# A change to a kernel

A Trainium2 kernel in raw Bass. Each change is traced through the code before it is run; then its result is given, and at the end why.

## The inputs

From the reference program:

~~~python
D_MODEL = 1024
BATCH = 1
SEQ = 512
DEPTH = 2
GRID_W = 64
CTX_LEN = 256
HEAD_DIM = 64
NA_HEADS = 4
NA_WIN_R = 8
NA_WIN_C = 16
NA_QCB = 16
NA_BAND = 32
FNET_GROUPS = 4
FNET_GROUP_DIM = 64
SWA_HEADS = 4
SWA_KV_HEADS = 2
SWA_WINDOW = 128
SWA_BLOCK = 128
HGRN_HEADS = 4
HGRN_DK = 64
HGRN_DV = 64
HGRN_CHUNK = 64
ROPE_THETA = 10000.0
EPS = 1e-6
W_A = NA_HEADS * HEAD_DIM
W_B = FNET_GROUPS * FNET_GROUP_DIM
W_C = SWA_HEADS * HEAD_DIM
W_C_KV = SWA_KV_HEADS * HEAD_DIM
W_DK = HGRN_HEADS * HGRN_DK
W_DV = HGRN_HEADS * HGRN_DV
D_MIX = W_A + W_B + W_C + W_DV
IN_SPLITS = (W_A, W_A, W_A, W_B, W_C, W_C_KV, W_C_KV, W_DK, W_DK, W_DK, W_DV, W_DV)
D_IN = sum(IN_SPLITS)
D_FF = -(-8 * D_MODEL // (3 * 256)) * 256
kernel_name = "hybrid_natten_fnet_swa_hgrn2_dit"
F32 = jnp.float32
_drawn_inputs = setup_inputs
def setup_inputs(seed: int = 0) -> dict:
    key = jax.random.key(seed)
    ks = jax.random.split(key, 20)
    nrm = lambda k, shape, s: jax.random.normal(k, shape, F32) * s
    return {
        'x': nrm(ks[0], (BATCH, SEQ, D_MODEL), 1.0),
        'c': nrm(ks[1], (BATCH, D_MODEL), 1.0),
        'ctx': nrm(ks[2], (BATCH, CTX_LEN, D_MODEL), 1.0),
        'c_ctx': nrm(ks[3], (D_MODEL,), 1.0),
        'w_ada': nrm(ks[4], (DEPTH, D_MODEL, 6 * D_MODEL), 0.5 * D_MODEL ** -0.5),
        'b_ada': nrm(ks[5], (DEPTH, 6 * D_MODEL), 0.02),
        'g_pre_mix': 1.0 + nrm(ks[6], (DEPTH, D_MODEL), 0.1),
        'g_post_mix': 1.0 + nrm(ks[7], (DEPTH, D_MODEL), 0.1),
        'g_pre_ffn': 1.0 + nrm(ks[8], (DEPTH, D_MODEL), 0.1),
        'g_post_ffn': 1.0 + nrm(ks[9], (DEPTH, D_MODEL), 0.1),
        'w_in': nrm(ks[10], (DEPTH, D_MODEL, D_IN), D_MODEL ** -0.5),
        'w_out': nrm(ks[11], (DEPTH, D_MIX, D_MODEL), D_MIX ** -0.5),
        'na_rpb': nrm(ks[12], (DEPTH, NA_HEADS, 2 * NA_WIN_R - 1, 2 * NA_WIN_C - 1), 0.2),
        'w_fnet': nrm(ks[13], (DEPTH, W_B, W_B), W_B ** -0.5),
        'swa_sink': nrm(ks[14], (DEPTH, SWA_HEADS), 1.0),
        'hgrn_lb_logits': nrm(ks[15], (2, DEPTH, W_DK), 1.0),
        'hgrn_norm_g': 1.0 + nrm(ks[16], (DEPTH, W_DV), 0.1),
        'w_ffn_in': nrm(ks[17], (DEPTH, D_MODEL, 2 * D_FF), D_MODEL ** -0.5),
        'w_ffn_out': nrm(ks[18], (DEPTH, D_FF, D_MODEL), D_FF ** -0.5),
    }
def setup_inputs(seed=0):
    import zlib
    import numpy as np
    out = dict(_drawn_inputs(seed))
    spreads = {}
    factors = {'na_rpb': 8.0, 'swa_sink': 8.0, 'hgrn_lb_logits': 3.341}
    for name, (base, spread) in spreads.items():
        noise = np.random.default_rng([zlib.crc32(name.encode()), seed]).standard_normal(out[name].shape)
        drawn = base * np.exp(spread * noise) if base else spread * noise
        out[name] = __import__('jax').numpy.asarray(drawn.astype(out[name].dtype))
    for name, factor in factors.items():
        out[name] = (out[name] * factor).astype(out[name].dtype)
    return out
~~~

## The kernel

This version passes the check below. Parts that the changes do not touch are left out, as marked.

~~~python
from contextlib import ExitStack
import numpy as np
import concourse.bass as bass
from concourse import mybir
from concourse.alu_op_type import AluOpType as ALU
ACT = mybir.ActivationFunctionType
AX_X = mybir.AxisListType.X
F32 = mybir.dt.float32
F32R = mybir.dt.float32r
U8 = mybir.dt.uint8
P = 128
D = 1024
NC = D // P
LAT, CTX = 512, 256
TOK = LAT + CTX
# ... lines 16 to 23 left out
N_PROJ, N_PROJ_CTX = 22, 12
ADA_ORDER = tuple(range(12)) + tuple(range(16, 40)) + tuple(range(12, 16))
PROJ_ORDER = (tuple(range(FF, QA)) + tuple(range(QD, N_PROJ)) + tuple(range(FF)) + tuple(range(QS, QD))
              + tuple(range(QA, QS)))
N_ALONE = 8
PAIRS_ALONE, PAIRS_BETWEEN, QUARTERS_AT = 8, 4, 12
FFN_CHUNKS = (8, 8, 6)
RING = 3
N_OUT = NC
# ... lines 33 to 38 stand in the diff
BAND = 32
BAND0 = (0, 8, 24, 32)
LEVELS = 7
ROOT_TABLES = "natural_log_exp_and_others"
KEYS = 640
STREAMS = ((0, LAT, 0), (LAT, TOK, 1))
# ... lines 45 to 48 left out
def tile_counts(layer):
    g = layer * 49
    at = {"proj": g}
# ... lines 52 to 54 left out
    for p, kc in enumerate(FFN_CHUNKS):
# ... lines 56 to 65 left out
STEP_AT = (0, 7, 10, 14, 16, 19) + tuple(19 + 3 * n for n in range(1, 13)) + \
    (57, 58, 60, 61, 63, 64, 66, 67, 70, 72, 75, 77) + (80, 84, 86, 88, 90, 93, 96)
N_STEPS = len(STEP_AT)
def steps_after(l):
    w = [block_width(l, blk) for blk in PROJ_ORDER[N_ALONE:]]
    total, past, given = NC * sum(w), 0, 0
    table = [[0] * NC for _ in PROJ_ORDER]
# ... lines 73 to 92 left out
def hybrid_kernel(nc, xT, cvec, wstream, adaT, badaT, gT, rpb, wf, sink, lbT, hgT, dftL, dftC, dftD, rotm,
                  rope, swamask, namask, lvmask, sqc, out):
    with ExitStack() as ctx:
        def sem(name):
            return ctx.enter_context(nc.semaphore(name))
# ... lines 98 to 102 left out
        def at(name, shape, dt, base, off=0):
            return nc.alloc_sbuf_tensor_at(name, shape, dt, offset=base + off)
        CH = TOK * 4
        r_x, r_h, r_big, r_f = region(NC * CH), region(2 * NC * CH), region(N_PROJ * CH), region(NC * CH)
        r_w, r_ada, r_cb = region(3 * 2 * D * 4), region(2 * D * 4), region(2 * D * 4)
# ... lines 108 to 110 left out
        h_hi = at("h_hi", [P, NC, TOK], F32R, r_h)
        h_lo = at("h_lo", [P, NC, TOK], F32R, r_h, NC * CH)
# ... lines 113 to 116 left out
        sq = at("sq", [P, 2, TOK], F32, r_big, 16 * CH)
        tmp = at("tmp", [P, 2, TOK], F32, r_big, 18 * CH)
        lnms = at("lnms", [P, TOK], F32, r_big, 20 * CH)
        rstd = at("rstd", [P, TOK], F32, r_big, 21 * CH)
        f_t = at("f_t", [P, NC, TOK], F32, r_f)
        raw = at("raw", [P, RING, D], F32, r_w)
        w_lo = at("w_lo", [P, RING, NC, P], F32R, r_w)
# ... lines 124 to 129 stand in the diff
            n = int(np.prod(shape[1:])) * (4 if dt == F32 else 1)
            small_top[0] += (n + 31) // 32 * 32
            assert small_top[0] <= 5700
            return at(name, shape, dt, r_sm, small_top[0] - (n + 31) // 32 * 32)
        consts = small("consts", [P, 3, P])
# ... lines 135 to 140 stand in the diff
        col_sc = small("col_sc", [P, NC, 2])
        col_gs = small("col_gs", [P, NC, 2])
        col_gg = small("col_gg", [P, NC, 2])
        eps_c = small("eps_c", [P, 1])
        sinks = small("sinks", [P, DEPTH, 4])
        sink8 = small("sink8", [P, DEPTH, 4])
        lbc = small("lbc", [P, 2, DEPTH, 2])
        lb = small("lb", [P, 2, 2])
        lb1 = small("lb1", [P, 2, 2])
        lbt = small("lbt", [P, 2, 2, 2])
        hgain = small("hgain", [P, DEPTH, 2])
        mx = small("mx", [P, 2, 2])
        nb = small("nb", [P, 3, 2])
        sums = small("sums", [P, 3, 2])
        rinv = small("rinv", [P, 3, 2])
        hmask = small("hmask", [P, LEVELS - 1, HD], U8)
        ident64 = small("ident64", [P, HD])
# ... lines 158 to 164 left out
        s_sb = at("s_sb", [P, 3, 2, 656], F32, r_h)
        pt_sb = at("pt_sb", [P, 2, 2 * KEYS], F32, r_h, 15744)
        na_b = at("na_b", [P, 9, 256], F32, u_at, FF * CH + 8704)
        na_v = at("na_v", [P, 2, 2, 256], F32, r_f, 2 * CH + 2048)
        na_r = at("na_r", [P, 2, 1024], F32, u_at, FF * CH)
        na_m = at("na_m", [P, 4, BAND], F32, u_at, FF * CH + 8192)
        na_q = at("na_q", [P, 2, 2, P], F32, r_f, 4 * CH)
        na_vs = at("na_vs", [P, 2, 2, 256], F32, r_f, 4 * CH + 2048)
        na_vc = at("na_vc", [P, 2, 256], F32, r_f, 2 * CH)
        sw_m = at("sw_m", [P, 3, 640], F32, r_h, 25984)
# ... lines 175 to 180 left out
        hk_l = pair("hk", lambda l: [P, 2, TOK], lambda p: (r_x, 2 * p * CH), lambda p: (r_f, 2 * p * CH))
        ha_l = pair("ha", lambda l: [P, 2, TOK], lambda p: (r_x, (4 + 2 * p) * CH), lambda p: (r_f, (4 + 2 * p) * CH))
        hq_l = pair("hq", lambda l: [P, 2, (TOK, LAT)[l]], lambda p: (r_f, 2 * p * CH), lambda p: (r_cb, 4096 * p))
        hs_l = pair("hs", lambda l: [P, (TOK, LAT)[l]], lambda p: (r_f, (6 + p) * CH), lambda p: (r_ada, 2048 * p))
        hd_l = pair("hd", lambda l: [P, 2, (TOK, LAT)[l] // 2], lambda p: (r_f, (4 + p) * CH),
                    lambda p: (r_ada, 4096 + 2048 * p))
        ho_l = pair("ho", lambda l: [P, (TOK, LAT)[l]], lambda p: (r_f, (4 + p) * CH), lambda p: (r_ada, 4096 + 2048 * p))
        hst_l = pair("hst", lambda l: [P, 2, 6, P], lambda p: ((r_f, 4 * CH), (u_at, QD * CH))[p],
                     lambda p: ((r_ada, 0), (u_at, QD * CH))[p])
        hkt_l = hk_l
        hms_l = [at(f"hms{l}", [P, TOK], F32, *((r_x, 4 * CH), (r_f, 4 * CH))[l]) for l in range(DEPTH)]
        hv = [at(f"hv{p}", [P, 6, P], F32, u_at, (IV + p) * CH) for p in range(2)]
        hatt = [at(f"hatt{p}", [P, 2, TOK], F32, u_at, (FF + 2 * p) * CH) for p in range(2)]
        ada_junk = at("ada_junk", [P, D], F32, u_at, UB * CH)
        hmask_f = at("hmask_f", [P, 2 * LEVELS, P], F32, r_f)
        psum = ctx.enter_context(nc.psum_tensor("psum", [P, 4096], F32))
        ps = [psum[:, 1024 * i:1024 * i + 1024] for i in range(4)]
# ... lines 198 to 200 left out
        raw_ld = [sem(f"raw_loaded{u}") for u in range(RING)]
        w_hi_done, w_lo_done = sem("w_hi_done"), sem("w_lo_done")
        blk_done = sem("block_product_done")
        bank_free = [sem(f"block_bank_free{u}") for u in range(2)]
        hid_hi_done, hid_lo_done = sem("hid_hi_done"), sem("hid_lo_done")
        ada_ld = [sem(f"ada_loaded{u}") for u in range(2)]
        ada_done, ada_copied = sem("ada_products_done"), sem("ada_copied")
# ... lines 208 to 213 stand in the diff
        sq_sum = sem("squares_summed")
        ada_0_ld = [sem(f"ada_first_loaded{k}") for k in range(ADA_FIRST)]
        ada_0_done = sem("ada_first_done")
        sq_ready, sq_used = sem("squares_ready"), sem("squares_used")
        rstd_ready = sem("rstd_ready")
        scaled = sem("scaled_ready")
        hhi_ready, hlo_ready = sem("h_hi_ready"), sem("h_lo_ready")
        x_upd, pn_m = sem("x_updated"), sem("post_norm_scaled")
        mix_done = sem("mixer_done")
        fn_ld, fn_a, fn_abe = sem("fnet_loaded"), sem("fnet_channels"), sem("fnet_channels_copied")
        fn_t, fn_te, fn_o = sem("fnet_tokens"), sem("fnet_tokens_folded"), sem("fnet_out")
        fn_s, fn_sc = sem("fnet_sine_sums"), sem("fnet_sine_sums_copied")
        at_ld, rope_ld = sem("swa_masks_loaded"), sem("rope_tables_loaded")
        na_ld = [sem(f"na_bias_loaded{u}") for u in range(2)]
        na_mask = sem("na_mask_loaded")
        na_bias, na_st = sem("na_bias_ready"), sem("na_block_staged")
        at_pre, at_pre_c = sem("attention_v_transposed"), sem("attention_v_copied")
        rope_p, rope_d = sem("rope_rotated"), sem("rope_done")
        at_s, at_m, at_n, at_p = sem("scores"), sem("score_max"), sem("score_max_negated"), sem("probs")
        at_r, at_k = sem("prob_sums_inverted"), sem("sink_column_restored")
        at_t, at_tc, at_pv = sem("probs_transposed"), sem("probs_t_copied"), sem("pv_done")
        at_q, at_o = sem("probs_scaled"), sem("attention_out_copied")
        nv_t, nv_c = sem("na_v_transposed"), sem("na_v_copied")
        hg_ld, hg_gate, hg_mc = sem("hgrn_masks_loaded"), sem("hgrn_gates"), sem("hgrn_masks_converted")
        hg_f = sem("hgrn_gates_bounded")
        def by_pair(name):
            return [sem(f"{name}{p}") for p in range(2)]
# ... lines 241 to 291 left out
        def tile_source(k):
            for l in range(DEPTH):
                b = k - 2 * TP[l]["proj"]
                if 0 <= b < N_PROJ:
                    return k - b + PROJ_ORDER[b]
            return k
        STEPS = [steps_after(l) for l in range(DEPTH)]
        def first_units(k):
            return ada_0[0][:, 2 * k:2 * k + 2] if k < 6 else ada_0[1][:, 2 * k - 12:2 * k - 10]
        @block.sync
        def _(sp):
# ... lines 303 to 314 stand in the diff
                    sp.dma_start(raw[:, k % RING], wstream[tile_source(k)]).then_inc(raw_ld[k % RING], 16)
            def bias_table(l, cb):
                if cb >= 2:
                    sp.wait_ge(na_bias, 4 * l + cb - 1)
                for rq in range(ROWS):
# ... lines 320 to 322 left out
                    sp.dma_start(dst, src).then_inc(na_ld[cb % 2], 16)
            def attention_tables(l):
                sp.wait_ge(mix_done, MIXERS * l + 1)
                sp.dma_start(sw_r[:], rotm).then_inc(rope_ld, 16)
                sp.dma_start(sw_cs[:], rope).then_inc(rope_ld, 16)
# ... lines 328 to 334 stand in the diff
                first_out = 2 * TP[l]["wout"]
                stream(first, first_out)
                attention_tables(l)
                stream(first_out, first_out + RING)
                sp.wait_ge(blk_done, first_out)
                sp.dma_start(sw_m[:], swamask).then_inc(at_ld, 16)
                for cb in range(2, 4):
                    bias_table(l, cb)
                first = first_out + RING
            stream(first, N_TILES)
            outT = out.rearrange("(c p) t -> p c t", p=P)
            for c in range(0, NC, 2):
                sp.wait_ge(x_upd, 2 * DEPTH * NC - NC + c + 2)
                sp.dma_start(outT[:, c:c + 2], x[:, c:c + 2, 0:LAT]).then_inc(s_out, 16)
            sp.wait_ge(s_out, 16 * NC // 2)
        @block.gpsimd
        def _(pool):
            def ada_loads(p0, n):
                for q in range(p0, p0 + n):
                    for u in range(2):
                        pool.wait_ge(ada_done, 4 * q + (2 * u - 1))
                        pool.dma_start(ada_w[:, u], adaT[2 * ADA_ORDER[q] + (2 * ADA_FIRST + u)]).then_inc(ada_ld[u], 16)
# ... lines 357 to 361 left out
            def squares(g0, b0, n, T):
                for b in range(b0, min(b0 + n, N_OUT - 1)):
                    pool.wait_ge(bank_free[b % 2], g0 + b // 2 + 2)
                    f = f_t[:, b, 0:T]
                    link(pool.tensor_tensor(sq[:, 1 if b == 0 else 0, 0:T], f, f, ALU.mult))
                    if b:
                        link(pool.tensor_tensor(sq[:, 1, 0:T], sq[:, 1, 0:T], sq[:, 0, 0:T], ALU.add))
                    if b == N_OUT - 2:
                        pool.sem_inc(sq_sum, 1)
# ... lines 371 to 386 stand in the diff
                if l == 0:
                    ada_loads(1, PAIRS_ALONE + PAIRS_BETWEEN - 1)
                def stage(cb):
                    if cb >= 2:
                        pool.wait_ge(at_s, unit0["na", l] + 2 * (cb - 1))
# ... lines 392 to 411 left out
                if l == 0:
                    pool.wait_ge(mix_done, 2)
                    for k in range(2):
                        half = xT.rearrange("(k c p) t -> k p c t", k=2, p=P)[k]
                        pool.dma_start(x[:, NC // 2 * k:NC // 2 * (k + 1)], half).then_inc(x_back, 16)
# ... lines 417 to 425 left out
        def _(act):
# ... lines 427 to 431 left out
            def split_hi(k):
                if k < N_TILES:
                    act.wait_ge(raw_ld[k % RING], 16 * (k // RING + 1))
                    act.activation(w_hi[:, k % RING].rearrange("p c n -> p (c n)"), raw[:, k % RING], ACT.Copy)\
                       .then_inc(w_hi_done, 1)
# ... lines 437 to 443 left out
            def project(l, b):
# ... lines 445 to 447 left out
                act.activation(as_product(u_t[:, blk, 0:T], T), product_of(ps[b % 2], T),
                               ACT.Silu if blk >= QD else ACT.Copy).then_inc(bank_free[b % 2], 1)
# ... lines 450 to 468 left out
            def recurrence(l):
                T = width[l]
                hk, hs, hd, hkt, hms = hk_l[l], hs_l[l], hd_l[l], hkt_l[l], hms_l[l]
                def stage_keys(i, p):
# ... lines 473 to 480 left out
                    act.activation(hs[p][:, 0:T].rearrange("p (n two m) -> p two n m", two=2, m=m),
                                   facing(hk[p][:], m, T // (2 * m)), ACT.Copy).then_inc(hg_s[p], 1)
# ... lines 483 to 510 left out
                for d in (1, 0):
                    for p in range(2):
                        act.wait_ge(hg_kt[p], 2 * l + 2 - d)
                        act.activation(hkt[p][:, d], ps[2 + p][:, 0:TOK], ACT.Copy).then_inc(hg_ktc[p], 1)
# ... lines 515 to 517 left out
                for p in range(2):
                    act.wait_ge(hg_o[p], l + 1)
                    act.activation(hatt[p][:, 1, 0:T], ps[2 + p][:, 0:T], ACT.Copy)
                    act.activation(hkt[p][:, 0, 0:T], ps[2 + p][:, 0:T], ACT.Square).then_inc(hg_sq[p], 1)
                    yield
                for p in range(2):
# ... lines 524 to 526 left out
                    act.sem_inc(hg_rs[p], 1)
                    yield
                for _ in range(7):
# ... lines 530 to 533 left out
            def ffn_in(g0, n, T):
                for i in range(n):
# ... lines 536 to 539 left out
                    act.activation(as_product(tmp[:, 0, 0:T], T), product_of(ps[0], T), ACT.Silu)\
# ... lines 541 to 543 left out
                    act.activation(hid_hi[:, i, 0:T], tmp[:, 1, 0:T], ACT.Copy).then_inc(hid_hi_done, 1)
            nsq, nn = [0], [0]
            def mean_square(src, T, ready):
                for c in range(NC):
                    ready(c)
                    if nsq[0] >= 2:
                        act.wait_ge(sq_used, nsq[0] - 1)
                    act.activation(sq[:, c % 2, 0:T], src[:, c, 0:T], ACT.Square).then_inc(sq_ready, 1)
                    nsq[0] += 1
                inverse_root(T)
            def inverse_root(T):
                act.wait_ge(sq_used, nsq[0])
                link(act.activation(lnms[:, 0:T], ps[2][:, 0:T], ACT.Ln, bias=eps_c[:, 0:1], scale=1.0 / D))
                act.activation(rstd[:, 0:T], lnms[:, 0:T], ACT.Exp, scale=-0.5).then_inc(rstd_ready, 1)
            def late_mean_square(T):
                act.activation(lnms[:, 0:T], f_t[:, NC - 1, 0:T], ACT.Square).then_inc(sq_ready, 1)
                nsq[0] += 1
# ... lines 561 to 566 stand in the diff
                        nn[0] += 1
                        act.activation(h_hi[:, c, lo:hi], tmp[:, c % 2, lo:hi], ACT.Identity,
                                       bias=col_sh[:, c, v:v + 1]).then_inc(hhi_ready, 1)
            def attention(l):
                tiles = attention_tiles(l)
                u0 = unit0["na", l]
                U, s_swa = 2 * len(tiles), 2 * len(attention_plan("na", l))
                k0 = sum(2 * len(attention_plan("swa", m)) for m in range(l))
                for s in range(U + 2):
                    if s >= 2:
# ... lines 577 to 581 left out
                        act.activation(pt_sb[:, v % 2, 0:2 * n], pt_ps[:, 0:2 * n], ACT.Copy).then_inc(at_tc, 1)
# ... lines 583 to 588 left out
                        for j in range(2):
                            p = s_sb[:, s % 3, j, KEYS - n:last]
                            act.activation(p, p, ACT.Exp, bias=nb[:, s % 3, j:j + 1], scale=SCALE,
                                           accum_out=sums[:, s % 3, j:j + 1]).then_inc(at_p, 1)
            for u in range(2):
                act.sem_inc(bank_free[u], 1)
# ... lines 595 to 610 stand in the diff
                    pre_norm(TOK, lambda c: act.wait_ge(x_upd, 2 * l * NC - NC + c + 1))
                projections(l)
                attention(l)
                def sine_sums(b):
                    act.wait_ge(fn_s, 2 * l + b + 1)
                    for lo, n, _, z in folded_streams(T):
                        act.activation(fn_z[b][:, z + 1:z + n // 2], ps[b][:, 512 + z + 1:512 + z + n // 2], ACT.Copy)\
                           .then_inc(fn_sc, 1)
                for j in range(T // P):
                    act.wait_ge(fn_a, sum(width[:l]) // P + j + 1)
                    act.activation(fn_ab[:, j], ps[j % 2][:, 0:512], ACT.Copy).then_inc(fn_abe, 1)
                for n, c in enumerate(MIX_ORDER):
# ... lines 623 to 625 left out
                    act.activation(h_hi[:, c, 0:T], f_t[:, c, 0:T], ACT.Copy).then_inc(hhi_ready, 1)
# ... lines 627 to 630 left out
                pre_norm(T, lambda c: act.wait_ge(x_upd, 2 * l * NC + c + 1))
                for p, kc in enumerate(FFN_CHUNKS):
# ... lines 633 to 643 left out
        def _(pe):
# ... lines 645 to 651 left out
            def side_by_side(g0, rhs_hi, rhs_lo, kc, T, ready, order):
                for u in range(2):
                    pe.wait_ge(w_lo_done, 2 * g0 + u + 1)
# ... lines 655 to 661 left out
            def product_phase(g0, n, rhs_hi, rhs_lo, kc, T, ready=None, order=range(NC)):
                if ready:
                    side_by_side(g0, rhs_hi, rhs_lo, kc, T, ready, order[:kc])
                for b in range(2 if ready else 0, 2 * n):
                    pe.wait_ge(w_lo_done, 2 * g0 + b + 1)
# ... lines 667 to 670 left out
            def projections(l, ready):
# ... lines 672 to 674 left out
                for b in range(2, N_PROJ):
                    pe.wait_ge(w_lo_done, 2 * g0 + b + 1)
# ... lines 677 to 683 left out
            nsq = [0]
            def mean_square(T):
                for c in range(NC):
                    pe.wait_ge(sq_ready, nsq[0] + 1)
                    for lo, hi, _ in STREAMS[:2 if T == TOK else 1]:
                        mm = pe.matmul(ps[2][:, lo:hi], ones, sq[:, c % 2, lo:hi], start=c == 0, stop=c == NC - 1)
                    mm.then_inc(sq_used, 1)
                    nsq[0] += 1
            late = [0]
            def late_mean_square(T):
# ... lines 694 to 698 left out
                mm.then_inc(sq_used, 1)
# ... lines 700 to 847 left out
            def recurrence(l):
# ... lines 849 to 876 left out
                for d in (1, 0):
# ... lines 878 to 887 left out
                    for p in range(2):
                        pe.wait_ge(hg_ktc[p], 2 * l + 2 - d)
                        for j, c in enumerate(ORDER[d][:5]):
                            mm = pe.matmul(ps[2 + p][:, P * j:P * j + P], hkt[p][:, d, P * c:P * c + P], hv[p][:, c],
# ... lines 892 to 894 left out
                for p in range(2):
# ... lines 896 to 898 left out
                    for c in range(T // P):
                        o = ps[2 + p][:, P * c:P * c + P]
# ... lines 901 to 911 left out
                for p in range(2):
                    pe.wait_ge(hg_sq[p], l + 1)
                    for lo, hi, _ in STREAMS[:2 if T == TOK else 1]:
                        mm = pe.matmul(ps[2 + p][:, lo:hi], blockones, hkt[p][:, 0, lo:hi], start=True, stop=True)
                    mm.then_inc(hg_ms[p], 1)
                    yield
                yield from attention_prepared(l)
            hh = [0]
            def chunks_split(parts):
# ... lines 921 to 931 stand in the diff
                attention(l)
                fourier(l)
                product_phase(tp["wout"], N_OUT // 2, h_hi, h_lo, NC, T, chunks_split(1), MIX_ORDER)
                late_mean_square(T)
                mean_square(T)
                ready = chunks_split(2 if full[l] else 1)
                for p, kc in enumerate(FFN_CHUNKS):
# ... lines 939 to 944 left out
        def _(dve):
# ... lines 946 to 950 left out
            def split_lo(k):
                if k < N_TILES:
                    dve.wait_ge(w_hi_done, k + 1)
                    dve.tensor_tensor(w_lo[:, k % RING].rearrange("p c n -> p (c n)"), raw[:, k % RING],
                                      w_hi[:, k % RING].rearrange("p c n -> p (c n)").bitcast(F32), ALU.subtract)\
                       .then_inc(w_lo_done, 1)
            def ada_quarters(q, junk):
                l, ql = (ADA_ORDER[q] + ADA_FIRST) // (N_ADA // 2), (ADA_ORDER[q] + ADA_FIRST) % (N_ADA // 2)
                dve.wait_ge(ada_copied, q + 1)
                for u in range(2):
                    dve.wait_ge(ada_ld[u], 16 * q + 16)
                    for v in range(2):
                        dve.wait_ge(ada_done, 4 * q + (2 * u + v + 1))
                        dve.tensor_tensor_reduce(junk, ada_w[:, u], c_b[:, v], 1.0, 0.0, ALU.mult, ALU.add,
# ... lines 965 to 968 left out
                dst = ada_c[l][:].rearrange("p n v -> p (n v)")[:, 4 * ql:4 * ql + 4]
                dve.tensor_copy(dst, ada_t[:].rearrange("p u v -> p (u v)")).then_inc(ada_copied, 1)
                yield
            def ada_pair(q):
                for _ in ada_quarters(q, ps[3][:]):
                    pass
# ... lines 975 to 977 left out
            def lo_phase(g0, n, ada=(0, 0), add=False, T=TOK):
                for i in range(n):
                    for u in range(2):
                        k = 2 * (g0 + i) + u
                        split_lo(k + 2)
                        if add:
                            dve.wait_ge(blk_done, k + 1)
                            dst = f_t[:, 2 * i + u, 0:T]
                            dve.tensor_tensor(as_product(dst, T), as_product(dst, T), product_of(ps[u], T), ALU.add)\
                               .then_inc(bank_free[u], 1)
                    if i < ada[1]:
                        ada_pair(i + ada[0])
            def ffn_in(g0, q0, n, T, ada):
# ... lines 991 to 1003 stand in the diff
                    if i < ada[1]:
                        ada_pair(i + ada[0])
            def cols(l, chunk0, dst):
                b = bada[:, l, chunk0:chunk0 + NC].unsqueeze(2).to_broadcast([P, NC, 2])
                link(dve.tensor_tensor(dst[:], ada_c[l][:, chunk0:chunk0 + NC], b, ALU.add))
# ... lines 1009 to 1011 left out
            def pre_norm(l, sh, sc, g, T):
                cols(l, sh, col_sh)
                cols(l, sc, col_sc)
                link(dve.scalar_tensor_tensor(col_gs[:], col_sc[:], 1.0, gain(l, g), ALU.add, ALU.mult))
                nrs[0] += 1
                dve.wait_ge(rstd_ready, nrs[0])
                st = STREAMS[:2 if T == TOK else 1]
                for c in range(NC + 1):
                    if c >= 2:
                        dve.wait_ge(hlo_ready, nlo[0])
                    if c < NC:
                        for lo, hi, v in st:
                            dve.scalar_tensor_tensor(tmp[:, c % 2, lo:hi], x[:, c, lo:hi], col_gs[:, c, v:v + 1],
                                                     rstd[:, lo:hi], ALU.mult, ALU.mult).then_inc(scaled, 1)
                    if c:
                        for lo, hi, v in st:
                            nhi[0] += 1
                            nlo[0] += 1
                            dve.wait_ge(hhi_ready, nhi[0])
                            dve.scalar_tensor_tensor(h_lo[:, c - 1, lo:hi], tmp[:, (c - 1) % 2, lo:hi],
                                                     col_sh[:, c - 1, v:v + 1], h_hi[:, c - 1, lo:hi].bitcast(F32),
                                                     ALU.add, ALU.subtract).then_inc(hlo_ready, 1)
                dve.wait_ge(hlo_ready, nlo[0])
            def post_norm(l, gt, g, T):
                cols(l, gt, col_gg)
                link(dve.tensor_tensor(col_gg[:], col_gg[:], gain(l, g), ALU.mult))
# ... lines 1038 to 1040 left out
                for c in range(NC + 1):
                    if c < NC:
                        for lo, hi, v in st:
                            dve.scalar_tensor_tensor(f_t[:, c, lo:hi], f_t[:, c, lo:hi], col_gg[:, c, v:v + 1],
                                                     rstd[:, lo:hi], ALU.mult, ALU.mult).then_inc(pn_m, 1)
# ... lines 1046 to 1063 left out
            def attention_prepared(l):
                sw_t, sw_v = sw_t_l[l], sw_v_l[l]
                dve.wait_ge(at_pre, l + 1)
                dve.tensor_copy(sw_v[:].rearrange("p j d -> p (j d)"), ps[3][:, 0:TOK]).then_inc(at_pre_c, 1)
                yield
                dve.wait_ge(rope_ld, 32 * (l + 1))
                for n, blk in enumerate((KS, QS, QS + 1)):
# ... lines 1071 to 1075 left out
                    dve.tensor_tensor(u_t[:, blk, 0:LAT], sw_t[:, 0], sw_t[:, 1], ALU.add).then_inc(rope_d, 1)
# ... lines 1077 to 1089 left out
            def attention(l):
# ... lines 1091 to 1093 left out
                def score_max(s):
# ... lines 1095 to 1115 left out
                    if kind == "na":
                        dve.tensor_scalar(nb[:, s % 3], mx[:, s % 2], -SCALE, None, ALU.mult).then_inc(at_n, 1)
                    else:
                        a = s % 2
                        dve.scalar_tensor_tensor(nb[:, s % 3], mx[:, s % 2], -SCALE, sinks[:, l, a:4 - a:3 - 2 * a],
                                                 ALU.mult, ALU.min).then_inc(at_n, 1)
                def normalise(v):
# ... lines 1123 to 1129 left out
                    for j in range(2):
                        p = s_sb[:, v % 3, j, KEYS - n:KEYS]
                        dve.tensor_scalar(p, p, rinv[:, v % 3, j:j + 1], None, ALU.mult).then_inc(at_q, 1)
# ... lines 1133 to 1164 left out
                dve.sem_inc(mix_done, 1)
            def level_masks():
                dve.wait_ge(hg_ld, 16)
                for g in range(2):
                    r, t = slice(64 * g, 64 * g + 64), slice(64 * g, 64 * g + 64)
                    dve.tensor_tensor(hmask[r], hmask_f[r, 0:LEVELS - 1, t], hmask_f[r, LEVELS:2 * LEVELS - 1, t], ALU.add)\
                       .then_inc(hg_mc, 1)
                link(dve.tensor_tensor(ident64[:], ident[:, 0:64], ident[:, 64:128], ALU.add))
                dve.wait_ge(hg_mc, 2)
            def projections(l):
# ... lines 1175 to 1182 stand in the diff
                for b in range(N_ALONE, N_PROJ):
                    for k in range(NC):
                        if l == 0 and k % 4 == 2 and 0 <= b - QUARTERS_AT < 2 * PAIRS_BETWEEN:
                            next(quarters)
                        if k == NC // 2:
                            split_lo(2 * g0 + b + 2)
                        for _ in range(STEPS[l][b][k]):
                            next(steps)
            def recurrence(l):
# ... lines 1192 to 1200 left out
                def keys_up(i, p):
# ... lines 1202 to 1204 left out
                    dve.tensor_tensor(k, k, decay_across(l, p, i, LEVEL_AT[i], nbk, False), ALU.mult).then_inc(hg_u[p], 1)
                def queries_up(i, p):
# ... lines 1207 to 1209 left out
                    dve.tensor_tensor(q, q, decay_across(l, p, i, LEVEL_AT[i], nq, True), ALU.mult).then_inc(hg_q[p], 1)
                def mask_in(i, p):
# ... lines 1212 to 1214 left out
                    dve.copy_predicated(compact(p), mask, halves(ps[2 + p])).then_inc(hg_m[p], 1)
                for p in range(2):
                    dve.wait_ge(hg_v[p], l + 1)
                    dve.tensor_copy(hv[p][:].rearrange("p c d -> p (c d)"), ps[2 + p][:, 0:TOK]).then_inc(hg_vc[p], 1)
                    dve.wait_ge(hg_gate, 2 * l + p + 1)
                    for d in range(2 if l else 0):
# ... lines 1221 to 1223 left out
                        dve.sem_inc(hg_f, 1)
                    dve.tensor_tensor(ho[p][:, 0:T], hk[p][:, 0, 0:T], hk[p][:, 1, 0:T], ALU.add).then_inc(hg_init[p], 1)
# ... lines 1226 to 1236 left out
                    dve.sem_inc(hg_t[p], 1)
# ... lines 1238 to 1252 left out
                for d in (1, 0):
                    for p in range(2):
                        yield
                    for p in range(2):
# ... lines 1257 to 1265 left out
                        dve.sem_inc(hg_st[p], 1)
# ... lines 1267 to 1269 left out
                for p in range(2):
# ... lines 1271 to 1274 left out
                    if p:
                        dve.sem_inc(mix_done, 1)
                    yield
                yield from attention_prepared(l)
            def fourier(l):
                T = width[l]
                for b in range(2):
# ... lines 1282 to 1290 left out
                    for lo, n, _, z in st:
                        cosines = ps[b][:, z:z + n // 2 + 1]
                        dve.tensor_tensor(fn_f[:, b, lo:lo + n // 2 + 1], cosines, fn_z[b][:, z:z + n // 2 + 1], ALU.add)
                        ins = dve.tensor_tensor(backwards(fn_f[:, b, lo + n // 2 + 1:lo + n]), cosines[:, 1:n // 2],
                                                fn_z[b][:, z + 1:z + n // 2], ALU.subtract)
                    ins.then_inc(fn_te, 1)
                for n in range(2):
                    dve.wait_ge(fn_o, 2 * l + n + 1)
                    ins = dve.tensor_copy(f_t[:, 2 + n, 0:T], ps[2 + n][:, 0:T])
                ins.then_inc(mix_done, 1)
            def gate_bounds():
                link(dve.tensor_scalar(sink8[:], sinks[:], 1.0 / SCALE, None, ALU.mult))
                dve.tensor_scalar(sinks[:], sinks[:], -1.0, None, ALU.mult)
                link(dve.tensor_tensor(lb[:], lbc[:, :, 0], lbc[:, :, 1], ALU.max))
                for j in range(2):
                    ins = dve.tensor_tensor(lbt[:, j], lbc[:, :, j], lb[:], ALU.subtract)
                ins.then_inc(consts_done, 1)
                dve.wait_ge(consts_done, 3)
                link(dve.tensor_tensor(lb1[:], lbt[:, 0], lbt[:, 1], ALU.add))
# ... lines 1310 to 1343 stand in the diff
                    dve.wait_ge(bank_free[u], tp["wout"] + 1)
                attention(l)
                for n, c in enumerate(MIX_ORDER):
                    if n == NC - 2:
                        fourier(l)
                    nhi[0] += 1
                    nlo[0] += 1
                    dve.wait_ge(hhi_ready, nhi[0])
                    dve.tensor_tensor(h_lo[:, c, 0:T], f_t[:, c, 0:T], h_hi[:, c, 0:T].bitcast(F32),
                                      ALU.subtract).then_inc(hlo_ready, 1)
                for i in range(N_OUT // 2):
                    for u in range(2):
                        split_lo(2 * tp["wout"] + 2 * i + u + 2)
# ... lines 1357 to 1360 left out
                pre_norm(l, SH2, SC2, G_PRE_FFN, T)
                for p, kc in enumerate(FFN_CHUNKS):
# ... lines 1363 to 1365 left out
                    lo_phase(tp["out", p], N_OUT // 2, ada=a, add=p > 0, T=T)
# ... lines 1367 to 1451 left out
~~~

## The check

Each version is built for the chip and then run in the instruction-level simulator with its race detector on. The run must end, and the outputs must be finite and agree with the reference within bounds. A version can fail by a data race, a semaphore race, a deadlock, NaN or inf, wrong values, a read of memory that it has not written, or a refusal by the build. The simulator fills memory that was never written with NaN and refuses most reads of bytes that still belong to an earlier tile.

## Change 1, to the kernel above

~~~diff
--- before.py
+++ after.py
@@ -33,6 +33,9 @@
 SH1, SC1, GT1, SH2, SC2, GT2 = (NC * i for i in range(6))
 N_ADA = 6 * NC
 ADA_FIRST = (SC1 + NC) // 2
+ON_TENSOR = (3, 5, 7, 9, 11, 13)
+ON_VECTOR = tuple(k for k in range(2 * ADA_FIRST) if k not in ON_TENSOR)
+SPLITS_AFTER = 3
 G_PRE_MIX, G_POST_MIX, G_PRE_FFN, G_POST_FFN = range(4)
 RPB_W = 64
 RPB_PAD = 16
@@ -124,6 +127,9 @@
         w_hi = at("w_hi", [P, RING, NC, P], F32R, r_w, RING * D * 4)
         ada_0 = [at("ada_0a", [P, 12, D], F32, r_big), at("ada_0b", [P, 4, D], F32, r_f)]
         ada_w = at("ada_w", [P, 2, D], F32, r_ada)
+        ada_0j = at("ada_0j", [P, D], F32, r_h)
+        c_row = at("c_row", [P, P], F32, r_f, 4 * D * 4)
+        ada_0t = at("ada_0t", [P, 2, D], F32, r_f, 4 * D * 4)
         c_b = at("c_b", [P, 2, D], F32, r_cb)
         small_top = [0]
         def small(name, shape, dt=F32):
@@ -135,6 +141,7 @@
         ones, ident, blockones = consts[:, 0], consts[:, 1], consts[:, 2]
         ada_c = [small(f"ada_c{l}", [P, N_ADA, 2]) for l in range(DEPTH)]
         ada_t = small("ada_t", [P, 2, 2])
+        c_col = small("c_col", [P, 2, NC])
         bada = small("bada", [P, DEPTH, N_ADA])
         gcol = small("gcol", [P, DEPTH, 4, NC])
         col_sh = small("col_sh", [P, NC, 2])
@@ -208,6 +215,10 @@
         x_back = sem("x_loaded_again")
         x_ld = [sem(f"x_loaded{k}") for k in range(2)]
         s_in, s_cin, s_cb = sem("inputs_loaded"), sem("c_loaded"), sem("c_activated")
+        s_sqc, s_colb = sem("squares_loaded"), sem("c_columns_activated")
+        s_row0, s_col, s_colt = sem("c_rows_cleared"), sem("c_rows_loaded"), sem("c_rows_turned")
+        x_sq, x_sum, x_sums = sem("x_squares_ready"), sem("x_square_added"), sem("x_squares_summed")
+        ada_0_t, ada_0_tc, ada_0_m = sem("ada_first_turned"), sem("ada_first_turned_copied"), sem("ada_first_products")
         s_out = sem("output_stored")
         consts_done = sem("small_consts_done")
         dve_chain, act_chain, pool_chain = sem("dve_chain"), sem("act_chain"), sem("pool_chain")
@@ -303,12 +314,14 @@
             for v in range(2):
                 sp.dma_start(c_b[:, v], bass.AP(cvec.tensor, v * D, [[0, P], [1, D]])).then_inc(s_cin, 16)
             for k in range(ADA_FIRST):
-                if k == ADA_FIRST // 2 + 1:
-                    sp.wait_ge(x_ld[0], 16)
                 sp.dma_start(first_units(k), adaT[2 * k:2 * k + 2].rearrange("u p d -> p u d")).then_inc(ada_0_ld[k], 16)
-                if k == ADA_FIRST // 2:
-                    for u in range(RING):
+                if k < 2:
+                    half = xT.rearrange("(k c p) t -> k p c t", k=2, p=P)[k]
+                    sp.dma_start(x[:, NC // 2 * k:NC // 2 * (k + 1)], half).then_inc(x_ld[k], 16)
+                if k == 1:
+                    for u in range(2):
                         sp.dma_start(raw[:, u], wstream[tile_source(u)]).then_inc(raw_ld[u], 16)
+            sp.dma_start(raw[:, 2], wstream[tile_source(2)]).then_inc(raw_ld[2], 16)
             def stream(k0, k1):
                 for k in range(k0, k1):
                     sp.wait_ge(blk_done, k - RING + 1)
@@ -328,7 +341,7 @@
                 sp.dma_start(na_m[:], namask).then_inc(na_mask, 16)
                 for cb in range(2):
                     bias_table(l, cb)
-            sp.wait_ge(ada_0_done, 4 * ADA_FIRST)
+            sp.wait_ge(ada_0_done, 2 * len(ON_VECTOR) + 1)
             sp.dma_start(hmask_f[:], lvmask).then_inc(hg_ld, 16)
             first = RING
             for l in range(DEPTH):
@@ -371,16 +384,21 @@
             def folded_tables(dst, table, n):
                 pool.dma_start(dst[:, :, 0:n // 2 + 1], table[:, :, 0, 0:n // 2 + 1]).then_inc(fn_ld, 16)
                 pool.dma_start(dst[:, :, n // 2 + 1:n], table[:, :, 1, 1:n // 2]).then_inc(fn_ld, 16)
-            pool.dma_start(consts[:], sqc.rearrange("k p n -> p k n")).then_inc(s_in, 16)
-            pool.wait_ge(ada_0_ld[0], 16)
-            for k in range(2):
-                half = xT.rearrange("(k c p) t -> k p c t", k=2, p=P)[k]
-                pool.dma_start(x[:, NC // 2 * k:NC // 2 * (k + 1)], half).then_inc(x_ld[k], 16)
+            pool.wait_ge(s_row0, 1)
+            pool.dma_start(c_row[0:2 * NC], cvec.rearrange("v (k p) -> (v k) p", p=P)).then_inc(s_col, 16)
+            pool.dma_start(consts[:], sqc.rearrange("k p n -> p k n")).then_inc(s_sqc, 16)
             pool.dma_start(bada[:], badaT).then_inc(s_in, 16)
             pool.dma_start(gcol[:], gT).then_inc(s_in, 16)
             pool.dma_start(sinks[:], bass.AP(sink.tensor, 0, [[0, P], [4, DEPTH], [1, 4]])).then_inc(s_in, 16)
             pool.dma_start(lbc[:], lbT).then_inc(s_in, 16)
             pool.dma_start(hgain[:], hgT).then_inc(s_in, 16)
+            for c in range(1, NC):
+                pool.wait_ge(x_sq, c + 1)
+                left = sq[:, 0] if c == 1 else tmp[:, 0]
+                pool.tensor_tensor(tmp[:, 0], left, sq[:, c % 2], ALU.add).then_inc(x_sum, 1)
+                pool.wait_ge(x_sum, c)
+            pool.sem_inc(x_sums, 1)
+            pool.wait_ge(ada_0_ld[ADA_FIRST - 1], 16)
             for u in range(2):
                 pool.dma_start(ada_w[:, u], adaT[2 * ADA_FIRST + u]).then_inc(ada_ld[u], 16)
             for l in range(DEPTH):
@@ -561,6 +579,8 @@
                 inverse_root(T)
             def pre_norm(T, ready):
                 mean_square(x, T, ready)
+                modulate(T)
+            def modulate(T):
                 for c in range(NC):
                     for lo, hi, v in STREAMS[:2 if T == TOK else 1]:
                         act.wait_ge(scaled, nn[0] + 1)
@@ -595,16 +615,38 @@
             act.wait_ge(s_cin, 32)
             act.activation(c_b[:].rearrange("p v d -> p (v d)"), c_b[:].rearrange("p v d -> p (v d)"),
                            ACT.Silu).then_inc(s_cb, 1)
+            act.wait_ge(s_colt, 1)
+            act.activation(c_col[:].rearrange("p v k -> p (v k)"), ps[3][:, 0:2 * NC], ACT.Silu).then_inc(s_colb, 1)
             act.preload_act_table_set(ROOT_TABLES)
+            def x_squares(half):
+                act.wait_ge(x_ld[half], 16)
+                for c in range(NC // 2 * half, NC // 2 * (half + 1)):
+                    if c >= 2:
+                        act.wait_ge(x_sum, c - 1)
+                    act.activation(sq[:, c % 2], x[:, c], ACT.Square).then_inc(x_sq, 1)
+            def turned_copy(n):
+                act.wait_ge(ada_0_t, n + 1)
+                if n >= 2:
+                    act.wait_ge(ada_0_m, n - 1)
+                act.activation(ada_0t[:, n % 2], ps[n % 2][:], ACT.Copy).then_inc(ada_0_tc, 1)
+            x_squares(0)
+            turned_copy(0)
+            x_squares(1)
             for u in range(2):
                 act.wait_ge(raw_ld[u], 16)
                 act.activation(w_hi[:, u].rearrange("p c n -> p (c n)"), raw[:, u], ACT.Copy).then_inc(w_hi_done, 1)
+            for n in range(1, len(ON_TENSOR) - 1):
+                turned_copy(n)
             for l in range(DEPTH):
                 tp, T = TP[l], width[l]
                 if l == 0:
-                    act.wait_ge(s_in, 16 * 6)
                     act.wait_ge(consts_done, 1)
-                    pre_norm(TOK, lambda c: act.wait_ge(x_ld[2 * c // NC], 16))
+                    act.sem_inc(sq_ready, 1)
+                    nsq[0] += 1
+                    inverse_root(TOK)
+                    turned_copy(len(ON_TENSOR) - 1)
+                    act.wait_ge(s_in, 16 * 5)
+                    modulate(TOK)
                     act.wait_ge(consts_done, 2)
                     act.activation(lbt[:], lbt[:], ACT.Exp).then_inc(consts_done, 1)
                 else:
@@ -921,11 +963,42 @@
                 base = hh[0]
                 hh[0] += NC * parts
                 return lambda k: pe.wait_ge(hlo_ready, base + (k + 1) * parts)
+            def first_modulation():
+                def turn(n):
+                    k = ON_TENSOR[n]
+                    pe.wait_ge(ada_0_ld[k // 2], 16)
+                    if n >= 2:
+                        pe.wait_ge(ada_0_tc, n - 1)
+                    for j in range(NC):
+                        mm = pe.transpose(ps[n % 2][:, P * j:P * j + P], first_units(k // 2)[:, k % 2, P * j:P * j + P], ident)
+                    mm.then_inc(ada_0_t, 1)
+                def products(n):
+                    pe.wait_ge(ada_0_tc, n + 1)
+                    for j in range(NC):
+                        mm = pe.matmul(ps[3][:, 512 + 2 * n:514 + 2 * n], ada_0t[:, n % 2, P * j:P * j + P], c_col[:, :, j],
+                                       start=j == 0, stop=j == NC - 1)
+                    mm.then_inc(ada_0_m, 1)
+                pe.wait_ge(s_sqc, 16)
+                pe.wait_ge(s_col, 16)
+                pe.transpose(ps[3][:, 0:P], c_row[:], ident).then_inc(s_colt, 1)
+                turn(0)
+                pe.wait_ge(s_colb, 1)
+                for n in range(1, len(ON_TENSOR)):
+                    if n == len(ON_TENSOR) - 1:
+                        pe.wait_ge(x_sums, 1)
+                        for lo, hi, _ in STREAMS:
+                            mm = pe.matmul(ps[2][:, lo:hi], ones, tmp[:, 0, lo:hi], start=True, stop=True)
+                        mm.then_inc(sq_used, 1)
+                        nsq[0] += 1
+                    turn(n)
+                    products(n - 1)
+                products(len(ON_TENSOR) - 1)
             for l in range(DEPTH):
                 tp, T = TP[l], width[l]
                 if l == 0:
-                    pe.wait_ge(s_in, 16 * 6)
-                mean_square(TOK)
+                    first_modulation()
+                else:
+                    mean_square(TOK)
                 projections(l, chunks_split(2))
                 for u in range(2):
                     pe.wait_ge(bank_free[u], tp["wout"] + 1)
@@ -991,13 +1064,13 @@
                 for i in range(n):
                     k = 2 * (g0 + i)
                     split_lo(k + 2)
-                    split_lo(k + 3)
                     dve.wait_ge(blk_done, k + 2)
                     dve.wait_ge(bank_free[0], i + (g0 + 2))
                     dve.wait_ge(hid_lo_done, i + (q0 + 1))
                     dve.wait_ge(hid_hi_done, i + (q0 + 1))
                     dve.tensor_tensor(as_product(tmp[:, 1, 0:T], T), as_product(tmp[:, 0, 0:T], T), product_of(ps[1], T),
                                       ALU.mult).then_inc(bank_free[1], 1)
+                    split_lo(k + 3)
                     dve.wait_ge(hid_hi_done, i + (q0 + 2))
                     dve.tensor_tensor(hid_lo[:, i, 0:T], tmp[:, 1, 0:T], hid_hi[:, i, 0:T].bitcast(F32),
                                       ALU.subtract).then_inc(hid_lo_done, 1)
@@ -1175,8 +1248,8 @@
                 g0 = TP[l]["proj"]
                 for b in range(N_ALONE):
                     split_lo(2 * g0 + b + 2)
-                    if l == 0 and b < N_ALONE - 1:
-                        ada_pair(b + 1)
+                    if l == 0:
+                        ada_pair(b)
                 if l == 0:
                     level_masks()
                 steps, quarters = recurrence(l), pairs_between()
@@ -1310,34 +1383,35 @@
                 link(dve.reciprocal(lb1[:], lb1[:]))
                 link(dve.tensor_tensor(lb[:], lbt[:, 1], lb1[:], ALU.mult))
                 link(dve.tensor_tensor(lb1[:], lbt[:, 0], lb1[:], ALU.mult))
+            dve.memset(c_row[:], 0.0).then_inc(s_row0, 1)
             dve.memset(eps_c[:], EPS).then_inc(consts_done, 1)
             for count in (hid_hi_done, hid_lo_done, ada_done, ada_copied):
                 dve.sem_inc(count, 1)
             dve.wait_ge(s_cb, 1)
-            for k in range(2 * ADA_FIRST):
-                if k % 2 == 0:
-                    dve.wait_ge(ada_0_ld[k // 2], 16)
+            for n, k in enumerate(ON_VECTOR):
+                dve.wait_ge(ada_0_ld[k // 2], 16)
                 for v in range(2):
-                    if 2 * k + v:
-                        dve.wait_ge(ada_0_done, 2 * k + v)
-                    dve.tensor_tensor_reduce(ps[3][:], first_units(k // 2)[:, k % 2], c_b[:, v], 1.0, 0.0, ALU.mult,
+                    if 2 * n + v:
+                        dve.wait_ge(ada_0_done, 2 * n + v)
+                    dve.tensor_tensor_reduce(ada_0j[:], first_units(k // 2)[:, k % 2], c_b[:, v], 1.0, 0.0, ALU.mult,
                                              ALU.add, ada_c[0][:, k, v:v + 1]).then_inc(ada_0_done, 1)
-            for u in range(2):
-                dve.wait_ge(w_hi_done, u + 1)
-                dve.tensor_tensor(w_lo[:, u].rearrange("p c n -> p (c n)"), raw[:, u],
-                                  w_hi[:, u].rearrange("p c n -> p (c n)").bitcast(F32), ALU.subtract)\
-                   .then_inc(w_lo_done, 1)
-            dve.wait_ge(s_in, 16 * 6)
+                if n == SPLITS_AFTER - 1:
+                    for u in range(2):
+                        split_lo(u)
+            dve.wait_ge(ada_0_m, len(ON_TENSOR))
+            dve.tensor_copy(ada_c[0][:, ON_TENSOR[0]:ON_TENSOR[-1] + 1:2],
+                            ps[3][:, 512:512 + 2 * len(ON_TENSOR)].rearrange("p (n v) -> p n v", v=2)).then_inc(ada_0_done, 1)
+            dve.wait_ge(s_in, 16 * 5)
+            dve.wait_ge(s_sqc, 16)
             for k in range(2):
                 dve.wait_ge(x_ld[k], 16)
-            dve.wait_ge(ada_0_done, 4 * ADA_FIRST)
+            dve.wait_ge(ada_0_done, 2 * len(ON_VECTOR) + 1)
             for l in range(DEPTH):
                 tp, T = TP[l], width[l]
                 if l:
                     dve.wait_ge(ada_copied, 41)
                 pre_norm(l, SH1, SC1, G_PRE_MIX, TOK)
                 if l == 0:
-                    ada_pair(0)
                     gate_bounds()
                 projections(l)
                 for u in range(2):
~~~

### Trace

1. The hunks in order.
   - Constants: six units `ON_TENSOR`; the other ten of 2*`ADA_FIRST` = 16 are `ON_VECTOR`.
   - Buffers: `ada_0j` in r_h; `c_row` and `ada_0t` both at r_f+16384.
   - Small tensor `c_col`.
   - Eleven new semaphores.
   - SP: x halves move onto this queue; raw slot 2 loads last; a wait on `x_ld[0]` goes.
   - SP: the wait before `hmask_f` changes count.
   - Pool: `c_row` load, `s_sqc`, sums of squares into `tmp[:, 0]`.
   - ACT: `modulate` split out; then c columns, x squares, turned copies.
   - PE: `first_modulation` with ps[0], ps[1], ps[2], ps[3].
   - DVE: `split_lo(k + 3)` moves in `ffn_in`; `ada_pair(0)` moves into `projections`; setup is rewritten.

2. Space. `ada_0a` is 12*4096 = 49152 bytes = 16 CH, so it ends where `sq` starts. r_f is 24576 bytes; `ada_0b` takes 16384 and `ada_0t` 8192, ending exactly at the limit. `c_col` adds 64 bytes. Printed small tensors: consts 1536, ada_c 768, ada_t 32, c_col 64, bada 384, gcol 256, four col tensors 256, eps to hgain 256, mx to rinv 128, hmask 384, ident64 256: 4320 against 5700. Lines 158 to 164 are left out, so the total cannot be completed; the growth is small.

3. Does `c_row` hold defined bytes when PE turns it? DVE clears all 128 rows and raises `s_row0`; Pool waits, loads rows 0:16, raises `s_col`; PE waits 16. The transpose puts c[v, 128k+p] at ps[3][p, 8v+k], and ACT reads exactly columns 0:16 into `c_col[:, v, k]`. `ada_0t` later overwrites `c_row`; ACT has by then waited on `s_colt`, raised by that transpose.

4. Numbers of a turned unit. `first_units` row p holds output channel p. After transposing block j, partition d', column 128j+p holds weight (128j+d', p). As stationary operand with moving `c_col[:, :, j]`, [128, 2] at step 8, the eight matmuls sum over all 1024 inputs to [p, v]. All operands are F32, the PSUM outputs included, so each is legal.

5. PSUM bits. Each product group starts with `start=j == 0` in bank 7. The Trainium skill's PSUM page says such a start clears written-bits of the bank but keeps data. Groups run one after another, so finished pairs 512..523 survive; no open group is cleared. ACT reads c columns in bank 6, while products write bank 7.

6. Slot reuse, run by hand. turn(0): ps[0], no wait. turn(1): ps[1]. turn(2): ps[0] after `ada_0_tc` ≥ 1, copy 0 finished. turn(5): ps[1] after ≥ 4, copy 3 finished. `turned_copy(2)` waits `ada_0_m` ≥ 1, so products(0) has released `ada_0t` slot 0; copy 5 waits ≥ 4, products(3). products(n) waits `ada_0_tc` ≥ n+1. The loads for units 3, 5, 7, 9, 11, 13 are `ada_0_ld` 1 to 6, each waited for. products(5) waits for all six copies, so the later projection matmuls find ps[0] and ps[1] free.

7. Can the engines block one another? ACT's `x_squares` needs Pool, which needs only `s_row0` from DVE's first instruction. `turned_copy(0)` needs turn(0), which precedes PE's wait on `s_colb`, already raised earlier in ACT order. DVE stops after three units for `w_hi_done` 1 and 2; ACT reaches these after `x_squares(1)`, with no DVE dependence. ACT then does copies 1 to 4; PE reaches n = 5 with products(3), needing only `ada_0_tc` ≥ 4. It runs the ones matmul before turn(5). ACT's `inverse_root` wants `sq_used` ≥ 1 and is met; then copy 5. DVE waits `ada_0_m` ≥ 6. No cycle.

8. Squares. ACT c = 2 overwrites `sq[:, 0]` after `x_sum` ≥ 1, the add reading both slots; c = 3 overwrites slot 1 after ≥ 2; c = 7 after ≥ 6. Pool's add c waits `x_sq` ≥ c+1 and follows each add by `x_sum` ≥ c, which covers the skill's caution on consecutive GpSimd instructions. After c = 7 `x_sums` is raised. The total covers eight chunks; the ones matmul sums partitions over 0:512 and 512:768, one bank each.

9. Does the count shift break later means? ACT raises `sq_ready` once, nsq = 1; PE's nsq is also 1 with one `sq_used`. Later both add equally in the printed parts; PE's late lines 694 to 698 are left out. In the FFN pre-norm, ACT's nsq is 2 after the late square: c = 0 waits `sq_used` ≥ 1, c = 1 waits ≥ 2, the late product. The slot guard still holds relatively.

10. Could DVE overwrite `tmp[:, 0]` too soon in pre_norm? It waits `rstd_ready`, raised after ACT's `sq_used` wait, which follows PE's read; closed.

11. `ada_0_done`. n = 0, v = 0 has no wait; then 1; middle n = 5 waits 10 and 11; the last waits 19 and leaves 20. The copy makes 21 = 2*10+1, matching both waiters. Destination 3:14:2 gives six columns, [P, 6, 2] against 12 PSUM values. Each wait also orders the repeated write of `ada_0j`. ACT's first write of that r_h memory as `h_hi` follows `scaled`, which DVE raises after the 21.

12. SP's `hmask_f`, 7168 bytes, lands over units 12 and 13. DVE's unit-12 reads are within 21; PE's unit-13 read precedes `ada_0_m` 6, which precedes the copy in 21. Ordered.

13. Input counts: `s_in` now has bada, gcol, sinks, lbc, hgain: five, waits 16*5. ident and ones are covered by `s_sqc` on PE and DVE. x is waited through `x_ld` by ACT and DVE.

14. `ada_pair(b)` for b = 0..7 covers the same pairs as 0 plus 1..7. Its junk in ps[3] follows `ada_0_m` 6 and, through it, ACT's c-column read. `ada_w` loads twice, each counted 16.

15. `split_lo(u)` for u = 0, 1 has the removed lines' wait and increment. In `ffn_in`, could the later split starve PE? The multiply needs `blk_done` k+2, whose blocks need lo splits through index k+1; `split_lo(k + 3)` is not among them. ACT's hi copy needs the multiply, now earlier. `hid_lo` still follows. Middle ACT lines are left out, but the move takes a wait off the multiply.

16. No printed line gives a failure. The riskiest access is `ada_0t` over `c_row` and under reuse; `s_colt` and `ada_0_m` ≥ n-1 close it. The remaining risk lies in unseen waiters on altered counts. The forecast is a pass.

Verdict before the run: it passes the check (chance of passing: 83 in 100).

### Result

The version passed the check.

## Why change 1 passed

A near version failed with a data race:

~~~text
PsumBankConflict: PSUM bank conflict (core 0): Activation READ(psum) and the earlier PE WRITE(psum) both use PSUM bank 5, partitions 0-31, and nothing orders them: the earlier instruction is PE instruction #89 and engine Activation is only synchronized with PE instructions through #75.
Prior Instruction I-2692 :  PE Matmult out=[dt.float32@psum_set+2824:[[4096, 128], [1, 2]]] in=[dt.float32@c_col_73_set+5:[[16, 128], [8, 2]], dt.float32@ada_0t_67_set+640:[[2048, 128], [1, 128]]] start_tensor_calc=False stop_tensor_calc=False tile_size=(128, 128) tile_position=(0, 0) 
[cut]
~~~

From that version to this one (the hunks that bear on the fault; 4 others are left out):

~~~diff
--- before.py
+++ after.py
@@ -128,4 +128,5 @@
         ada_0 = [at("ada_0a", [P, 12, D], F32, r_big), at("ada_0b", [P, 4, D], F32, r_f)]
         ada_w = at("ada_w", [P, 2, D], F32, r_ada)
+        ada_0j = at("ada_0j", [P, D], F32, r_h)
         c_row = at("c_row", [P, P], F32, r_f, 4 * D * 4)
         ada_0t = at("ada_0t", [P, 2, D], F32, r_f, 4 * D * 4)
@@ -974,5 +976,5 @@
                     pe.wait_ge(ada_0_tc, n + 1)
                     for j in range(NC):
-                        mm = pe.matmul(ps[2][:, TOK + 2 * n:TOK + 2 * n + 2], ada_0t[:, n % 2, P * j:P * j + P], c_col[:, :, j],
+                        mm = pe.matmul(ps[3][:, 512 + 2 * n:514 + 2 * n], ada_0t[:, n % 2, P * j:P * j + P], c_col[:, :, j],
                                        start=j == 0, stop=j == NC - 1)
                     mm.then_inc(ada_0_m, 1)
@@ -1394,5 +1394,5 @@
                     if 2 * n + v:
                         dve.wait_ge(ada_0_done, 2 * n + v)
-                    dve.tensor_tensor_reduce(ps[3][:], first_units(k // 2)[:, k % 2], c_b[:, v], 1.0, 0.0, ALU.mult,
+                    dve.tensor_tensor_reduce(ada_0j[:], first_units(k // 2)[:, k % 2], c_b[:, v], 1.0, 0.0, ALU.mult,
                                              ALU.add, ada_c[0][:, k, v:v + 1]).then_inc(ada_0_done, 1)
                 if n == SPLITS_AFTER - 1:
@@ -1401,5 +1401,5 @@
             dve.wait_ge(ada_0_m, len(ON_TENSOR))
             dve.tensor_copy(ada_c[0][:, ON_TENSOR[0]:ON_TENSOR[-1] + 1:2],
-                            ps[2][:, TOK:TOK + 2 * len(ON_TENSOR)].rearrange("p (n v) -> p n v", v=2)).then_inc(ada_0_done, 1)
+                            ps[3][:, 512:512 + 2 * len(ON_TENSOR)].rearrange("p (n v) -> p n v", v=2)).then_inc(ada_0_done, 1)
             dve.wait_ge(s_in, 16 * 5)
             dve.wait_ge(s_sqc, 16)
~~~

The riskiest place is where the six products land. PE issues `products(4)` after the ones matmul into `ps[2]`. ACT may then be in `inverse_root`, whose Ln reads `ps[2][:, 0:T]` with T = 768: psum columns 2048 to 2815, banks 4 and 5. No PE wait before `products(4)` covers that read; only `products(5)` waits for copy 5, which ACT issues after it.

The near version wrote the products at `ps[2][:, TOK + 2 * n:...]`. The message's PE write at 2824 is 2048 + 768 + 8, so n = 4; `ada_0t` offset 640 and `c_col` offset 5 give j = 5. Columns 2824 and 2825 lie in bank 5, beside the columns Ln reads. The ACT instruction is cut off; likely it is that Ln, since the turned copies read banks 0 to 3.

The rule is in the message and in the Trainium skill's PSUM page: two engines on one bank and quadrant must be ordered, even at disjoint columns. Here `ps[3][:, 512 + 2 * n:514 + 2 * n]` is columns 3584 to 3595, bank 7. ACT's c columns are in bank 6.

The move holds only because the DVE junk left `ps[3][:]` for `ada_0j`, and DVE reads the products after `dve.wait_ge(ada_0_m, len(ON_TENSOR))`. A chip run is not run.

The trace in hindsight. The forecast was right. Step 5 decided it, placing the products in bank 7 and ACT's read in bank 6; step 11 covers `ada_0j` and the copy's place. Neither sets the products against the Ln read of banks 4 and 5, and step 16 names `ada_0t` over `c_row` as riskiest, so the reason is partial.

Step 7 is false in "needs only `s_row0`": Pool also has `pool.wait_ge(x_sq, c + 1)`, met by ACT's squares in turn, so no cycle follows.

Steps 2, 9 and 15 rested partly on left-out lines. The pass settles, for the simulator, the small-tensor total, the late-mean counts and the altered waiters that step 16 left open.

To carry over. When matmul outputs are moved into unused columns of PSUM, work out the bank numbers and check every other engine's access to that bank, not just the columns, for an ordering wait.
